# A change to a kernel

A Trainium2 kernel in raw Bass. Each change is traced through the code before it is run; then its result is given, and at the end why.

## The inputs

From the reference program:

~~~python
D_MODEL = 1024
BATCH = 1
SEQ = 256
DEPTH = 2
NUM_MIXERS = 4
RMS_EPS = 1e-6
ROPE_THETA = 500000.0
ATTN_BLOCK = 128
SSM_D_INNER = 2 * D_MODEL
SSM_HEAD_DIM = 64
SSM_N_HEADS = SSM_D_INNER // SSM_HEAD_DIM
SSM_D_STATE = 128
SSM_N_GROUPS = 8
SSM_CONV = 4
SSM_CHUNK = 128
SSM_BC_DIM = SSM_N_GROUPS * SSM_D_STATE
SSM_CONV_DIM = SSM_D_INNER + 2 * SSM_BC_DIM
SSM_IN_COLS = SSM_D_INNER + SSM_CONV_DIM + SSM_N_HEADS
SSM_DT_MIN = 0.001
SSM_DT_MAX = 0.1
MLA_N_HEADS = 16
MLA_Q_LORA = 3 * D_MODEL // 8
MLA_KV_LORA = D_MODEL // 4
MLA_NOPE_DIM = 128
MLA_ROPE_DIM = 64
MLA_V_DIM = 128
MLA_QK_DIM = MLA_NOPE_DIM + MLA_ROPE_DIM
MLA_WIDTH = MLA_N_HEADS * MLA_V_DIM
MLA_IN_COLS = MLA_Q_LORA + MLA_KV_LORA + MLA_ROPE_DIM + MLA_WIDTH
FOX_N_HEADS = 16
FOX_HEAD_DIM = 128
FOX_WIDTH = FOX_N_HEADS * FOX_HEAD_DIM
FOX_IN_COLS = 3 * FOX_WIDTH + FOX_N_HEADS + FOX_WIDTH
FOX_F_BIAS_MEAN = 3.0
DIL_CONFIGS = ((128, 1), (512, 4), (2048, 16))
DIL_N_HEADS = 8
DEPTH_2 = 1
def setup_inputs(seed=0):
    out = dict(first_inputs(seed))
    for name, value in second_inputs(seed + 1).items():
        if name != "x":
            out[name + "_2"] = value
    return out
def setup_inputs(seed=0):
    import zlib
    import numpy as np
    out = dict(_drawn_inputs(seed))
    spreads = {}
    factors = {'ssm_D': 5.974,
     'ssm_norm_w': 3.597,
     'mla_q_norm_w': 8.0,
     'mla_kv_norm_w': 8.0,
     'cmp_pos_k_2': 64.0,
     'cmp_pos_v_2': 23.49,
     'conv_b_2': 3.808,
     'conv_ln_g_2': 2.893,
     'conv_ln_b_2': 8.0,
     'b_conv_out_2': 4.987,
     'ffn_conv_b_2': 4.095,
     'g_ple_2': 21.632}
    for name, (base, spread) in spreads.items():
        noise = np.random.default_rng([zlib.crc32(name.encode()), seed]).standard_normal(out[name].shape)
        drawn = base * np.exp(spread * noise) if base else spread * noise
        out[name] = __import__('jax').numpy.asarray(drawn.astype(out[name].dtype))
    for name, factor in factors.items():
        out[name] = (out[name] * factor).astype(out[name].dtype)
    return out
~~~

## The kernel

This version passes the check below. Parts that the changes do not touch are left out, as marked.

~~~python
from contextlib import ExitStack
import numpy as np
import concourse.bass as bass
from concourse import mybir
P = 128
T = 256
TB = T // P
DM = 1024
KD = DM // P
EPS = 1e-6
SSM_DI, SSM_H, SSM_G, SSM_N = 2048, 32, 8, 128
SSM_PAIRS = SSM_DI // P
SSM_CT = (SSM_DI + 2 * SSM_G * SSM_N) // P
SSM_TAPS = 4
MLA_H, MLA_Q, MLA_KV, MLA_R, MLA_D = 16, 384, 256, 64, 128
NSA_G, NSA_J, NSA_D = 2, 4, 64
CMP_LEN, CMP_STRIDE, CMP_HID = 32, 16, 256
N_CMP = (T - CMP_LEN) // CMP_STRIDE + 1
CPAD = 32
NSA_UNITS = 16
GATES_BEFORE = [8, 9, 10, 11, 0, 1, 2, 3]
GATES_BETWEEN = [4, 5, 6, 12, 13, 14, 15, 7]
CONV_CT, CONV_TAPS = 4, 31
FF = 2816
KF = FF // P
FF_TAPS = 3
NEG = -1e30
MIX_TAPS = 5
NEWTON = 3
BLK = 8
SLAB = BLK * P
RAW_RING, PART_RING = 6, 6
PROJ_BANKS = 3
def weight_jobs():
    r = np.arange
    jobs = []
    def add(name, array, cols, consumer, kind="F", rows=None):
        jobs.append((name, array, np.asarray(cols), rows, kind, consumer))
    pad = lambda cols: np.concatenate([cols, np.full(P - len(cols), -1)])
    zero = SSM_DI
    add("dt", "ssm_in_w", pad(r(SSM_H) + 2 * SSM_DI + 2 * SSM_G * SSM_N), "dve")
    for c in range(SSM_CT):
        ch = conv_tile(c)
        add(f"xbc{c}", "ssm_in_w", zero + ch * P + r(P), "dve")
    for j in range(SSM_PAIRS):
        add(f"sz{j}", "ssm_in_w", j * P + r(P), "dve")
    for n in range(KD):
# ... lines 48 to 61 left out
    def head(h):
        add(f"kn{h}", "mla_ukv_w", h * 2 * P + r(P), "act")
        add(f"qn{h}", "mla_uq_w", h * 192 + r(P), "act")
# ... lines 65 to 74 left out
    def merge_gate(n):
        add(f"mg{n}", "w_in_2", merge0 + n * P + r(P), "dve")
# ... lines 77 to 117 left out
def conv_tile(c):
    return c + SSM_PAIRS if c < 16 else c - 16
K_OF = {"ssm_in_w": 8, "ssm_out_w": 16, "mla_in_w": 8, "mla_uq_w": 3, "mla_ukv_w": 2, "mla_out_w": 16,
        "w_in_2": 8, "w_cmp_k1_2": 16, "w_cmp_v1_2": 16, "w_cmp_k2_2": 2, "w_cmp_v2_2": 2, "w_conv_out_2": 4,
        "w_o_nsa_2": 4, "w_out_2": 8, "w_up_2": 8, "w_down_2": KF, "w_ple_gate_2": 8, "w_ple_2": 2}
class Job:
    def __init__(self, name, kind, kt, wide, block, out, consumer, used):
        self.name, self.kind, self.kt, self.wide, self.block, self.out = name, kind, kt, wide, block, out
        self.consumer, self.used = consumer, used
        self.n_out = TB if kind == "V" else 1
        self.blocks = kt * wide
        self.slab0, self.slab1 = block // BLK, (block + self.blocks - 1) // BLK
def plan():
# ... lines 131 to 134 left out
    for name, array, cols, _, kind, consumer in weight_jobs():
        kt, wide = K_OF[array], len(cols) // P
        if wide > 1 and block % wide:
            block += wide - block % wide
        j = jobs[name] = Job(name, kind, kt, wide, block, out, consumer, used[consumer])
# ... lines 140 to 147 left out
def vector_columns():
    at, c = {}, 0
    for name, n in [("norm0", 8), ("norm1", 8), ("final1", 8), ("sconv_w", SSM_CT * SSM_TAPS), ("sconv_b", SSM_CT),
                    ("ssm_d", 16), ("ssm_nw", 16), ("dt_bias", 1), ("a_log", 1), ("qnorm", 3), ("kvnorm", 2),
                    ("g_mix", 8), ("pos_k", 16), ("pos_v", 16), ("conv_w", CONV_CT * CONV_TAPS), ("conv_b", 4),
                    ("ln_g", 4), ("ln_b", 4), ("b_co", 8), ("g_ffn", 8), ("fconv_w", 2 * KF * FF_TAPS),
                    ("fconv_b", 2 * KF), ("g_ple", 8), ("g_final", 8)]:
        at[name] = c
        c += n
    return at, c
CONST_COLS = {"ident": 0, "swap": 128, "mask_s": 256, "mask_t": 384, "cmp_add": 768, "cmp_ok": 896,
              "cos": 1024, "sin": 1280}
N_CONST = 1536
def build(nc, slabs_dram, vec_dram, const_dram, x_dram, p_dram, out_dram):
    f32, f32r, bf16, i32 = mybir.dt.float32, mybir.dt.float32r, mybir.dt.bfloat16, mybir.dt.int32
    ALU, ACT, AX = mybir.AluOpType, mybir.ActivationFunctionType, mybir.AxisListType
# ... lines 164 to 166 left out
    with ctx:
        def sb(name, shape, dt=f32):
            return ctx.enter_context(nc.sbuf_tensor(name, shape, dt))
# ... lines 170 to 191 left out
        def v(name, i=0, rows=P):
            return vec[0:rows, VC[name] + i:VC[name] + i + 1]
# ... lines 194 to 197 left out
        def phase(start=0):
            cursor[0] = start
        def ar(name, shape, dt=f32):
            n = int(np.prod(shape)) * 4
            t = nc.alloc_sbuf_tensor_at(name, [P] + list(shape), dt, offset=base + cursor[0])
            cursor[0] += -(-n // 32) * 32
            assert cursor[0] <= arena_kb * 1024, (name, cursor[0])
            return t
        HEADS = 4
# ... lines 207 to 280 left out
        psum = [ctx.enter_context(nc.psum_tensor(f"ps{i}", [P, 512], f32)) for i in range(8)]
        PS_TR, PS_S, PS_Y, PS_M = psum[3], [psum[4], psum[5]], psum[6], psum[7]
        rstd = PS_M[:, T:2 * T]
        sems = {}
        def sem(name):
            if name not in sems:
                sems[name] = ctx.enter_context(nc.semaphore(name))
            return sems[name]
        def wait(eng, name, value):
            if value > 0:
                eng.wait_ge(sem(name), value)
        class Norm:
            count = squares = adds = scaled = parts = 0
            def __init__(self, src, kt, width, gain, ready, hi=None, lo=None, out=None, sqb=None, summed=False,
                         late=False, squared=True):
                self.src, self.kt, self.width, self.gain, self.ready = src, kt, width, gain, ready
                self.hi, self.lo, self.out, self.summed, self.late = hi, lo, out, summed, late
                self.sqb = sqb or (lambda k: sq[:, k, :])
                self.sum, self.col, self.root, self.rstd = sqsum[:, 0, :], 0, root, rstd
                self.i, self.spread, self.t0, self.a0 = Norm.count, Norm.count, Norm.squares, Norm.adds
                self.d0, self.p0 = Norm.scaled, Norm.parts
                self.left, self.read = Norm.scaled, Norm.count
                Norm.count += 1
                Norm.squares += kt if squared else 0
                Norm.adds += kt - 1 if summed and squared else 0
                Norm.scaled += 1 if late else kt
                Norm.parts += kt if hi else 0
        tile_of = lambda t: (lambda k: t[:, k, :])
        def evac(name):
            return lambda k: (f"{freed[jobs[f'{name}{k}'].out][0]}_evac", freed[jobs[f"{name}{k}"].out][1])
        into_u = dict(hi=tile_of(uh), lo=tile_of(ul), summed=True, late=True)
        n_ssm = Norm(tile_of(h), 8, DM, "norm0", lambda k: ("x_in", 16), **into_u)
        n_grp = []
        for g in range(SSM_G):
            n_grp.append(Norm((lambda k, g=g: gb[:, (2 * g + k) % 4, :]), 2, 256, ("ssm_nw", 2 * g),
                              (lambda k, g=g: ("gated", 2 * g + k + 1)),
                              (lambda k, g=g: ynh[:, 2 * g + k, :]), (lambda k, g=g: ynl[:, 2 * g + k, :]),
                              sqb=(lambda k, g=g: sq[:, (2 * g + k) % 8, :])))
        n_mla = Norm(tile_of(h), 8, DM, "norm1", evac("so"), **into_u)
        n_kv = Norm(tile_of(ckr), 2, MLA_KV, "kvnorm", evac("ckv"), tile_of(ckh), tile_of(ckl),
                    sqb=lambda k: sq[:, 4 + k, :])
        n_q = Norm(tile_of(cqr), 3, MLA_Q, "qnorm", evac("cq"), tile_of(cqh), tile_of(cql))
        n_fin1 = Norm(tile_of(h), 8, DM, "final1", evac("mo"), out=tile_of(h), summed=True, squared=False)
        n_mix = Norm(tile_of(h), 8, DM, None, evac("mo"), sqb=lambda k: sq[:, 2 * (k % 4):2 * (k % 4) + 2, :], **into_u)
        n_mix.sum, n_mix.col, n_mix.root, n_fin1.root = sqsum[:, 1, :], TB, late_tok, root1
        n_fin1.t0, n_fin1.a0, n_mix.left, n_mix.read = n_mix.t0, n_mix.a0, n_fin1.left, n_fin1.read
        n_mix.d0, n_fin1.d0 = n_fin1.d0, n_fin1.d0 + 1
        n_mix.spread, n_fin1.spread = n_fin1.i, n_mix.i
        n_fin1.rstd = PS_TR[:, T:2 * T]
        n_ln = Norm(tile_of(ccv), CONV_CT, CONV_CT * P, "ln_g", lambda k: ("ln_centred", 1), out=lambda k: sq[:, k, :],
                    sqb=lambda k: sq[:, 4 + k, :])
        n_ffn = Norm(tile_of(h), 8, DM, "g_ffn", evac("wo"), **into_u)
        n_ple = Norm(tile_of(h), 8, DM, "g_ple", evac("fd"), **into_u)
        n_fin2 = Norm(tile_of(h), 8, DM, "g_final", lambda k: ("ple_added", k + 1), out=tile_of(outb), summed=True)
        def gain(n, k):
            if n is n_mix:
                return gain12[:, k:k + 1]
            name, at = n.gain if isinstance(n.gain, tuple) else (n.gain, 0)
            return v(name, at + k)
        def rope_job(i):
            return f"qr{i - 1}" if i else "kr"
        block = ctx.enter_context(nc.Block())
        @block.sync
        def _(sp_):
            for s in range(n_slabs):
                if s == 1:
                    sp_.dma_start(vec[:], vec_dram).then_inc(sem("vec_in"), 16)
                    sp_.dma_start(h[:], x_dram).then_inc(sem("x_in"), 16)
                elif s == 2:
                    sp_.dma_start(cst[:], const_dram).then_inc(sem("const_in"), 16)
                wait(sp_, "wl_ready", s - RAW_RING + 1)
                sp_.dma_start(raw[:, s % RAW_RING, :], slabs_dram[s]).then_inc(sem(f"slab_in{s % RAW_RING}"), 16)
                if s == jobs["fg8"].slab0:
                    wait(sp_, "dve_evac", freed[jobs["wo7"].out][1])
                    sp_.dma_start(pin[:], p_dram).then_inc(sem("p_in"), 16)
            wait(sp_, "norm_scaled", n_fin2.d0 + 8)
            sp_.dma_start(out_dram, outb[:]).then_inc(sem("stored"), 16)
            sp_.wait_ge(sem("stored"), 16)
        @block.gpsimd
        def _(pool):
            for s in range(n_slabs):
                pool.wait_ge(sem("wh_ready"), s + 1)
                nc.gpsimd.tensor_tensor(wl[:, s % PART_RING, :], raw[:, s % RAW_RING, :],
                                        wh[:, s % PART_RING, :].bitcast(f32), ALU.subtract).then_inc(sem("wl_ready"), 1)
        @block.tensor
        def _(pe):
            seen = [0]
            def project(name, hi, lo, ready=None):
                j = jobs[name]
                for o in range(j.out, j.out + j.n_out):
                    if o >= PROJ_BANKS:
                        who, n = freed[o - PROJ_BANKS]
                        wait(pe, f"{who}_evac", n)
                outs = [psum[(j.out + t) % PROJ_BANKS] for t in range(j.n_out)]
                n_cols = j.wide * P
                for k in range(j.kt):
                    if ready:
                        ready(k)
                    b = j.block + k * j.wide
                    s = b // BLK
                    if s >= seen[0]:
                        pe.wait_ge(sem("wl_ready"), s + 1)
                        seen[0] = s + 1
                    c = (b % BLK) * P
                    w_h = wh[:, s % PART_RING, c:c + n_cols]
                    w_l = wl[:, s % PART_RING, c:c + n_cols]
                    for t, o in enumerate(outs):
                        first, last = k == 0, k == j.kt - 1
                        if j.kind == "F":
                            a_h, a_l = hi(k), lo(k)
                            res = o[:, 0:a_h.shape[-1]]
                            nc.tensor.matmul(res, w_h, a_h, start=first, stop=False)
                            nc.tensor.matmul(res, w_h, a_l, start=False, stop=False)
                            ins = nc.tensor.matmul(res, w_l, a_h, start=False, stop=last)
                        else:
                            rows = slice(t * P, (t + 1) * P)
                            a_h, a_l = hi(k)[:, rows], lo(k)[:, rows]
                            res = o[:, 0:n_cols]
                            nc.tensor.matmul(res, a_h, w_h, start=first, stop=False)
                            nc.tensor.matmul(res, a_h, w_l, start=False, stop=False)
                            ins = nc.tensor.matmul(res, a_l, w_h, start=False, stop=last)
                        if last:
                            ins.then_inc(sem("proj_done"), 1)
            def norm_sum(n):
                wait(pe, "norm_scaled", n.left)
                if n.summed:
                    pe.wait_ge(sem("sq_added"), n.a0 + n.kt - 1)
                for b in range(TB):
                    for k in range(1 if n.summed else n.kt):
                        if b == 0 and not n.summed:
                            wait(pe, "norm_sq", n.t0 + k + 1)
                        src, c = n.sum if n.summed else n.sqb(k), n.col + b
                        ins = nc.tensor.matmul(PS_M[:, c:c + 1], src[:, b * P:(b + 1) * P], ones[:, 0:1], start=k == 0,
                                               stop=n.summed or k == n.kt - 1)
                ins.then_inc(sem("norm_sum"), 1)
            def norm_spread(n):
                pe.wait_ge(sem("norm_root"), n.i + 1)
                for b in range(TB):
                    ins = nc.tensor.matmul(n.rstd[:, b * P:(b + 1) * P], n.root[:, b:b + 1].broadcast_to([P, P]), ident,
                                           start=True, stop=True)
                ins.then_inc(sem("norm_spread"), 1)
            def norm(n):
                norm_sum(n)
                norm_spread(n)
            def parts_ready(n):
                return lambda k: wait(pe, "norm_lo", n.p0 + k + 1)
            def parts_then_sum(*norms):
                def ready(k):
                    wait(pe, "norm_lo", norms[-1].p0 + k + 1)
                    if k == KD - 1:
                        for n in norms:
                            norm_sum(n)
                return ready
            u = lambda k: uh[:, k, :]
            u_lo = lambda k: ul[:, k, :]
            pe.wait_ge(sem("memset"), 2)
            project("dt", u, u_lo, parts_then_sum(n_ssm))
            for c in range(SSM_CT):
                project(f"xbc{c}", u, u_lo)
                if c == 0:
                    pe.wait_ge(sem("const_in"), 16)
                    norm_spread(n_ssm)
                if c == 9:
                    pe.wait_ge(sem("dt_scan"), 2)
                    pe.wait_ge(sem("masks"), 1)
                    for i, src in enumerate((dtT, acr)):
                        for b in range(TB):
                            o = PS_TR[:, (2 * i + b) * SSM_H:(2 * i + b + 1) * SSM_H]
                            ins = nc.tensor.transpose(o, src[0:SSM_H, b * P:(b + 1) * P], ident[0:SSM_H, 0:SSM_H])
                    ins.then_inc(sem("dt_tr"), 1)
            def x_transpose(j):
                wait(pe, "ssm_silu", 16 + j + 1)
                wait(pe, "xdt", j)
                if j == 0:
                    wait(pe, "dt_tok", 2)
                for b in range(TB):
                    ins = nc.tensor.transpose(PS_TR[:, b * P:(b + 1) * P], xs[:, j, b * P:(b + 1) * P], ident)
                ins.then_inc(sem("x_tr"), 1)
            def decay(hd):
                wait(pe, "decay_exp", hd - 1)
                o = PS_S[hd % 2][:, 0:3 * P]
                pick = sel[0:2 * SSM_H, hd:hd + 1].broadcast_to([2 * SSM_H, P])
                nc.tensor.matmul(o, pick, acp[0:2 * SSM_H, :], start=True, stop=False)
                nc.tensor.matmul(o, ident_b[:], mask_t[:], start=False, stop=True).then_inc(sem("decay"), 1)
            def cb_scores(g):
                wait(pe, "cb_evac", g)
                wait(pe, "norm_scaled", n_grp[g - 3].d0 + 2 if g >= 3 else 1)
                nc.tensor.matmul(PS_M[:, 0:T], bT[:, g, 0:P], cT[:, g, :], start=True, stop=True)
                nc.tensor.matmul(PS_M[:, T:T + P], bT[:, g, P:T], cT[:, g, P:T], start=True, stop=True,
                                 skip_group_check=True).then_inc(sem("cb"), 1)
            def head_out(hd):
                j, e = divmod(hd, 2)
                wait(pe, "decayed", hd + 1)
                wait(pe, "xdt", j + 1)
                if e == 0:
                    wait(pe, "y_read", j)
                o = PS_Y[64 * e:64 * e + 64, :]
                m = mb[:, hd % HEADS, :]
                nc.tensor.matmul(o[:, 0:T], xdt[:, j % 2, 0, e, :], m[:, 0:T], start=True, stop=False)
                nc.tensor.matmul(o[:, P:T], xdt[:, j % 2, 1, e, :], m[:, T:T + P], start=False, stop=True)\
                    .then_inc(sem("y"), 1)
            wait(pe, "decay_parts", 1)
            x_transpose(0)
            cb_scores(0)
            decay(0)
            decay(1)
            for j in range(SSM_PAIRS):
                project(f"sz{j}", u, u_lo)
                if j % 2 and j >= 3:
                    wait(pe, "cb_evac", min(SSM_G, (j + 3) // 2))
                    norm_sum(n_grp[(j - 3) // 2])
                if j + 1 < SSM_PAIRS:
                    x_transpose(j + 1)
                    decay(2 * j + 2)
                    decay(2 * j + 3)
                if j % 2 == 0 and j >= 4:
                    norm_spread(n_grp[(j - 4) // 2])
                head_out(2 * j)
                head_out(2 * j + 1)
                if j % 2 == 0 and j // 2 + 1 < SSM_G:
                    cb_scores(j // 2 + 1)
            def last_groups(k):
                if k == 1:
                    norm_spread(n_grp[6])
                elif k == 3:
                    norm_sum(n_grp[7])
                elif k == 12:
                    norm_spread(n_grp[7])
                wait(pe, "norm_lo", n_grp[0].p0 + k + 1)
            for n in range(KD):
                project(f"so{n}", tile_of(ynh), tile_of(ynl), last_groups if n == 0 else None)
            for i, n in enumerate(["ckv0", "ckv1", "cq0", "cq1", "cq2", "kr"]):
                project(n, u, u_lo, parts_then_sum(n_mla) if i == 0 else None)
                if n == "ckv1":
                    norm_spread(n_mla)
                elif n == "cq1":
                    norm_sum(n_kv)
                elif n == "cq2":
                    norm_spread(n_kv)
            norm_sum(n_q)
            def rope_swap(i):
                who, count = freed[jobs[rope_job(i)].out]
                pe.wait_ge(sem(f"{who}_evac"), count)
                wait(pe, "rope_swapped_read", i)
                if i == 0:
                    wait(pe, "xdt", 16)
                nc.tensor.matmul(PS_TR[:, 0:T], swap, rx[:, i % 2, :], start=True, stop=True)\
                    .then_inc(sem("rope_swap"), 1)
            rope_swap(0)
            for n in range(4):
                project(f"v{n}", tile_of(ckh), tile_of(ckl), parts_ready(n_kv) if n == 0 else None)
                if n == 0:
                    norm_spread(n_q)
            for i in range(8):
                project(f"qr{i}", tile_of(cqh), tile_of(cql), parts_ready(n_q) if i == 0 else None)
                if i:
                    rope_swap(i)
            rope_swap(8)
            def scores(hd):
                wait(pe, "act_evac", freed[jobs[f"qn{hd}"].out][1])
                wait(pe, "prob", hd - 1)
                o = PS_S[hd % 2]
                e, i = hd % 2, hd // 2
                rows = slice(64 * e, 64 * e + 64)
                if hd == 0:
                    wait(pe, "decay_exp", SSM_H)
                    wait(pe, "rope_out", 9)
                for b in range(TB):
                    cols = slice(0, P) if b == 0 else slice(P, 3 * P)
                    q_, nk = slice(b * P, (b + 1) * P), (b + 1) * P
                    nc.tensor.matmul(o[:, cols], qn[:, hd % 2, q_], kn[:, hd % 2, 0:nk], start=b == 0, stop=False,
                                     skip_group_check=True)
                    nc.tensor.matmul(o[:, cols], qr[rows, i, q_], kr[rows, 0:nk], start=False, stop=False,
                                     skip_group_check=True)
                    d = o[:, 0:P] if b == 0 else o[:, 2 * P:3 * P]
                    ins = nc.tensor.matmul(d, ident_b[:], mask_s[:], start=False, stop=True, skip_group_check=True)
                ins.then_inc(sem("score"), 1)
            def prob_transpose(hd):
                wait(pe, "prob_norm", hd + 1)
                wait(pe, "prob_tr_read", hd)
                if hd == 0:
                    wait(pe, "rope_swapped_read", 9)
                for c in range(3):
                    ins = nc.tensor.transpose(PS_TR[:, c * P:(c + 1) * P], pn[:, hd % 2, c * P:(c + 1) * P], ident)
                ins.then_inc(sem("prob_tr"), 1)
            def values(hd):
                wait(pe, "prob_tr_read", hd + 1)
                wait(pe, "att_read", hd)
                if hd == 0:
                    wait(pe, "y_read", 16)
                nc.tensor.matmul(PS_Y[:, 0:T], vn[:, 0, hd * P:(hd + 1) * P], pT[:, hd % 2, 0:T], start=True, stop=False)
                nc.tensor.matmul(PS_Y[:, P:T], vn[:, 1, hd * P:(hd + 1) * P], pT[:, hd % 2, T:T + P],
                                 start=False, stop=True).then_inc(sem("att"), 1)
            def head_proj(hd):
                project(f"kn{hd}", tile_of(ckh), tile_of(ckl))
                project(f"qn{hd}", tile_of(cqh), tile_of(cql))
            head_proj(0)
            scores(0)
            head_proj(1)
            scores(1)
            prob_transpose(0)
            for hd in range(MLA_H):
                if hd + 2 < MLA_H:
                    head_proj(hd + 2)
                if hd + 1 < MLA_H:
                    prob_transpose(hd + 1)
                project(f"mz{hd}", u, u_lo)
                if hd + 2 < MLA_H:
                    scores(hd + 2)
                values(hd)
            for n in range(KD):
                project(f"mo{n}", tile_of(ogh), tile_of(ogl), (lambda k: wait(pe, "att_lo", k + 1)) if n == 0 else None)
            for i in range(CONV_CT):
                project(f"cg{i}", u, u_lo, parts_then_sum(n_fin1, n_mix) if i == 0 else None)
                if i == 1:
                    norm_spread(n_mix)
                project(f"cv{i}", u, u_lo)
                if i == 1:
                    wait(pe, "prob_tr_read", MLA_H)
                    norm_spread(n_fin1)
            for n in ["kvc0", "kvc1", "nq0", "nq1", "nq2", "nq3", "ks", "kw", "vsw", "gates"] + \
                    [f"mg{n}" for n in GATES_BEFORE[0:2]]:
                project(n, u, u_lo)
            wait(pe, "norm_scaled", n_fin1.d0 + KD)
            wait(pe, "gates_sig", 1)
            for b in range(TB):
                ins = nc.tensor.transpose(PS_TR[:, b * P:(b + 1) * P], gT[:, b * P:(b + 1) * P], ident)
            ins.then_inc(sem("gates_tr"), 1)
            for s in "kv":
                project(f"h{s}", tile_of(cxh), tile_of(cxl), (lambda k: pe.wait_ge(sem("cmp_lo"), 1)) if s == "k" else None)
            for n in GATES_BEFORE[2:4]:
                project(f"mg{n}", u, u_lo)
            pe.wait_ge(sem("act_evac"), freed[jobs["hv"].out][1])
            pe.wait_ge(sem("gates_read"), 1)
            for n in range(2):
                ins = nc.tensor.transpose(PS_TR[:, n * P:(n + 1) * P], hg[:, n * P:(n + 1) * P], ident)
            ins.then_inc(sem("cmp_hid_tr"), 1)
            for i, s in enumerate("kv"):
                project(f"c{s}", (lambda k, i=i: hgh[:, k, 64 * i:64 * i + 64]), (lambda k, i=i: hgl[:, k, 64 * i:64 * i + 64]),
                        lambda k: pe.wait_ge(sem("cmp_hid_lo"), 1))
            for n in GATES_BEFORE[4:]:
                project(f"mg{n}", u, u_lo)
            pe.wait_ge(sem("act_evac"), freed[jobs["cv"].out][1])
            nc.tensor.transpose(PS_TR[:, 0:P], vcT[:, :], ident).then_inc(sem("vc_tr"), 1)
            pe.wait_ge(sem("conv_tap"), CONV_CT * (CONV_TAPS + 1))
            pe.wait_ge(sem("norm_scaled"), n_ln.left)
            for k in range(CONV_CT):
                ins = nc.tensor.matmul(PS_M[:, 0:T], ones[:], ccv[:, k, :], start=k == 0, stop=k == 3)
            ins.then_inc(sem("ln_sum"), 1)
            norm(n_ln)
            def cmp_scores(j):
                wait(pe, "cmp_read", j)
                pe.wait_ge(sem("norm_scaled"), n_ln.d0 + CONV_CT)
                for b in range(TB):
                    nc.tensor.matmul(PS_M[:, b * 64:b * 64 + 64], nq[:, j, b * P:(b + 1) * P], kcT[:], start=b == 0,
                                     stop=False, skip_group_check=True)
                nc.tensor.matmul(PS_M[:, 0:P], ident_b[:], cmp_add[:], start=False, stop=True,
                                 skip_group_check=True).then_inc(sem("cmp_score"), 1)
            def unit_scores(x):
                j, g, ty = x // 4, x // 2 % 2, x % 2
                wait(pe, "nprob", x - 1)
                if x == 0:
                    for n in ("nq3", "ks", "kw"):
                        wait(pe, "dve_evac", freed[jobs[n].out][1])
                if x == 0:
                    wait(pe, "prob", MLA_H)
                o, key, rows = PS_S[x % 2], (ksT, kwT)[ty], slice(64 * g, 64 * g + 64)
                for b in range(TB):
                    cols = slice(0, P) if b == 0 else slice(P, 3 * P)
                    nc.tensor.matmul(o[:, cols], nq[rows, j, b * P:(b + 1) * P], key[rows, 0:(b + 1) * P],
                                     start=b == 0, stop=False, skip_group_check=True)
                    d = o[:, 0:P] if b == 0 else o[:, 2 * P:3 * P]
                    ins = nc.tensor.matmul(d, ident_b[:], mask_s[:], start=False, stop=True, skip_group_check=True)
                ins.then_inc(sem("nscore"), 1)
            def unit_transpose(x):
                j, g, ty = x // 4, x // 2 % 2, x % 2
                wait(pe, "nprob_norm", x + 1)
                wait(pe, "nprob_tr_read", x)
                wait(pe, "cmp_tr_read", (x + 1) // 4)
                if x == 0:
                    wait(pe, "vc_read", 1)
                for c in range(3):
                    ins = nc.tensor.transpose(PS_TR[:, c * P:(c + 1) * P], npn[:, x % 2, c * P:(c + 1) * P], ident)
                ins.then_inc(sem("nprob_tr"), 1)
            def unit_accumulate(x):
                j, g, ty = x // 4, x // 2 % 2, x % 2
                wait(pe, "nprob_tr_read", x + 1)
                if x % 4 == 0:
                    wait(pe, "natt_lo", j)
                    wait(pe, "att_read", MLA_H)
                o = PS_Y[64 * g:64 * g + 64, :]
                vcol = slice(ty * P + 64 * g, ty * P + 64 * g + 64)
                nc.tensor.matmul(o[:, 0:T], vsw[:, 0, vcol], npT[:, x % 2, 0:T], start=ty == 0, stop=False,
                                 skip_group_check=True)
                nc.tensor.matmul(o[:, P:T], vsw[:, 1, vcol], npT[:, x % 2, T:T + P], start=False, stop=False,
                                 skip_group_check=True).then_inc(sem("nvalue"), 1)
            def cmp_transpose(j):
                wait(pe, "cmp_prob", j + 1)
                wait(pe, "nprob_tr_read", 4 * j + 3)
                nc.tensor.transpose(PS_TR[:, 0:P], cpn[:, :], ident).then_inc(sem("cmp_tr"), 1)
            def cmp_values(j):
                wait(pe, "cmp_tr_read", j + 1)
                for b in range(TB):
                    ins = nc.tensor.matmul(PS_Y[:, b * P:(b + 1) * P], vc[:, b, :], cpT[:], start=False, stop=b == 1,
                                           skip_group_check=True)
                ins.then_inc(sem("natt"), 1)
            unit_scores(0)
            unit_scores(1)
            unit_transpose(0)
            for x in range(NSA_UNITS):
                if x % 4 == 0:
                    cmp_scores(x // 4)
                if x + 2 < 16:
                    unit_scores(x + 2)
                if x % 2 == 0:
                    project(f"yb{x // 2}", tile_of(cnh), tile_of(cnl),
                            (lambda k: wait(pe, "conv_lo", k + 1)) if x == 0 else None)
                else:
                    project(f"mg{GATES_BETWEEN[x // 2]}", u, u_lo)
                if x % 4 == 2:
                    cmp_transpose(x // 4)
# ... lines 702 to 724 left out
        def _(act):
            split = [0]
            chain = [0]
            def link(ins):
                chain[0] += 1
                ins.then_inc(sem("act_chain"), 1)
                act.wait_ge(sem("act_chain"), chain[0])
            def feed(name):
                feed_slabs(min(jobs[name].slab0 + PART_RING - 1, n_slabs - 1))
            def feed_slabs(last):
                while split[0] <= last:
                    s = split[0]
                    act.wait_ge(sem(f"slab_in{s % RAW_RING}"), 16 * (s // RAW_RING + 1))
                    if s >= PART_RING:
                        act.wait_ge(sem("proj_done"), done_with[s - PART_RING])
                    nc.scalar.activation(wh[:, s % PART_RING, :], raw[:, s % RAW_RING, :], ACT.Copy)\
                        .then_inc(sem("wh_ready"), 1)
                    split[0] += 1
            def output(name, t=0):
                feed(name)
                o = jobs[name].out + t
                act.wait_ge(sem("proj_done"), o + 1)
                return psum[o % PROJ_BANKS]
            def square(n, k):
                wait(act, *n.ready(k))
                nc.scalar.activation(n.sqb(k), n.src(k), ACT.Square).then_inc(sem("norm_sq"), 1)
            def squares(n):
                for k in range(n.kt):
                    square(n, k)
            def square_and_high(n, k):
                wait(act, *n.ready(k))
                if n is n_mix:
                    if k >= 4:
                        act.wait_ge(sem("sq_added"), n.a0 + max(1, k - 4))
                    pair = n.sqb(k)
                    nc.scalar.activation(pair[:, 0, :], n.src(k), ACT.Square)
                    nc.scalar.activation(pair[:, 1, :], n.src(k), ACT.Square, scale=gain(n_fin1, k))\
                        .then_inc(sem("norm_sq"), 1)
                else:
                    nc.scalar.activation(n.sqb(k), n.src(k), ACT.Square).then_inc(sem("norm_sq"), 1)
                nc.scalar.activation(n.hi(k), n.src(k), ACT.Copy, scale=gain(n, k)).then_inc(sem("norm_hi"), 1)
            def feed_and_square(prefix, n):
                for k in range(KD):
                    feed(f"{prefix}{k}")
                    if k:
                        square_and_high(n, k - 1)
                square_and_high(n, KD - 1)
            def high_parts(n):
                for k in range(n.kt):
                    act.wait_ge(sem("norm_scaled"), n.d0 + k + 1)
                    nc.scalar.activation(n.hi(k), n.sqb(k), ACT.Copy).then_inc(sem("norm_hi"), 1)
# ... lines 776 to 794 left out
            def ssm_silu(c):
                act.wait_ge(sem("ssm_conv"), c + 1)
                dst = bT[:, c, :] if c < 8 else cT[:, c - 8, :] if c < 16 else xs[:, c - 16, :]
                nc.scalar.activation(dst, scv[:, c % 2, :], ACT.Silu, bias=v("sconv_b", c)).then_inc(sem("ssm_silu"), 1)
# ... lines 799 to 805 left out
            ssm_silu(SSM_CT - 1)
            def cb_evac(g):
                act.wait_ge(sem("cb"), g + 1)
                wait(act, "decayed", 4 * (g - 1))
                nc.scalar.activation(cbs[:, g % 2, :], PS_M[:, 0:3 * P], ACT.Copy).then_inc(sem("cb_evac"), 1)
            def decay_exp(hd):
                act.wait_ge(sem("decay"), hd + 1)
                wait(act, "decayed", hd - 1)
                o = PS_S[hd % 2]
                nc.scalar.activation(eb[:, hd % 2, 0:T], o[:, 0:T], ACT.Exp, bias=nacn[:, 0, hd:hd + 1])
                nc.scalar.activation(eb[:, hd % 2, T:T + P], o[:, T:T + P], ACT.Exp, bias=nacn[:, 1, hd:hd + 1])\
                    .then_inc(sem("decay_exp"), 1)
            feed("sz0")
            act.wait_ge(sem("dt_tok"), 2)
            act.wait_ge(sem("ssm_silu"), SSM_CT)
            cb_evac(0)
            decay_exp(0)
            decay_exp(1)
            for j in range(SSM_PAIRS):
                feed(f"sz{j}")
                if j % 2:
                    cb_evac((j + 1) // 2) if j + 1 < SSM_PAIRS else None
                act.wait_ge(sem("dve_evac"), freed[jobs[f"sz{j}"].out][1])
                wait(act, "z_gate", j)
                nc.scalar.activation(zb[:], szb[:, j % 2, :], ACT.Tanh, scale=0.5).then_inc(sem("z_tanh"), 1)
                if j + 1 < SSM_PAIRS:
                    decay_exp(2 * j + 2)
                    decay_exp(2 * j + 3)
                if j:
                    square(n_grp[(j - 1) // 2], (j - 1) % 2)
                if j % 2 == 0 and j >= 4:
                    high_parts(n_grp[(j - 4) // 2])
            feed("so0")
            square(n_grp[7], 1)
            high_parts(n_grp[6])
            high_parts(n_grp[7])
            feed_and_square("so", n_mla)
            feed("cq1")
# ... lines 844 to 857 left out
            def evac_head(hd):
                o = output(f"kn{hd}")
                wait(act, "score", hd - 1)
                nc.scalar.activation(kn[:, hd % 2, :], o[:, 0:T], ACT.Copy).then_inc(sem("act_evac"), 1)
                o = output(f"qn{hd}")
                nc.scalar.activation(qn[:, hd % 2, :], o[:, 0:T], ACT.Copy).then_inc(sem("act_evac"), 1)
            def prob(hd):
                act.wait_ge(sem("max"), hd + 1)
                wait(act, "prob_tr", hd - 1)
                o, s = PS_S[hd % 2], (MLA_D + MLA_R) ** -0.5
                for b, c in enumerate((slice(0, P), slice(P, 3 * P))):
                    ins = nc.scalar.activation(pn[:, hd % 2, c], o[:, c], ACT.Exp, bias=nm[:, hd % 2, b:b + 1], scale=s,
                                               accum_out=rs[:, hd % 2, b:b + 1])
                ins.then_inc(sem("prob"), 1)
            def prob_evac(hd):
                act.wait_ge(sem("prob_tr"), hd + 1)
                wait(act, "att", hd - 1)
                nc.scalar.activation(pT[:, hd % 2, :], PS_TR[:, 0:3 * P], ACT.Copy).then_inc(sem("prob_tr_read"), 1)
# ... lines 876 to 895 left out
            def scaled_output(name):
                feed(name)
                act.wait_ge(sem("dve_evac"), freed[jobs[name].out][1])
            def merge_gate(n):
                scaled_output(f"mg{n}")
                nc.scalar.activation(gm[:, n, :], gm[:, n, :], ACT.Sigmoid).then_inc(sem("merge_gate"), 1)
            def merge_gate_by_tanh(n):
                scaled_output(f"mg{n}")
                link(nc.scalar.activation(gm[:, n, :], gm[:, n, :], ACT.Tanh, scale=0.5))
                nc.scalar.activation(gm[:, n, :], gm[:, n, :], ACT.Copy, scale=0.5, bias=0.5)\
                    .then_inc(sem("merge_gate"), 1)
# ... lines 907 to 965 left out
            def nprob(x):
                act.wait_ge(sem("nmax"), x + 1)
                wait(act, "nprob_tr", x - 1)
                o = PS_S[x % 2]
                for b, c in enumerate((slice(0, P), slice(P, 3 * P))):
                    ins = nc.scalar.activation(npn[:, x % 2, c], o[:, c], ACT.Exp, bias=nnm[:, x % 2, b:b + 1],
                                               scale=NSA_D ** -0.5, accum_out=nrs[:, x % 2, b:b + 1])
                ins.then_inc(sem("nprob"), 1)
            def nprob_evac(x):
                act.wait_ge(sem("nprob_tr"), x + 1)
                wait(act, "nvalue", x - 1)
                nc.scalar.activation(npT[:, x % 2, :], PS_TR[:, 0:3 * P], ACT.Copy).then_inc(sem("nprob_tr_read"), 1)
# ... lines 978 to 1005 left out
            def ff_act(i):
                act.wait_ge(sem("ff_conv"), 2 * i + 1)
                wait(act, "ff_gated", i - 1)
                nc.scalar.activation(fge[:, i % 2, :], fcv[:, 2 * i % 4, :], ACT.Gelu_apprx_tanh, bias=v("fconv_b", 2 * i))\
                    .then_inc(sem("ff_gelu"), 1)
            def ff_high(i):
                act.wait_ge(sem("ff_gated"), i + 1)
                nc.scalar.activation(ffh[:, i, :], fgt[:, i % 2, :], ACT.Copy).then_inc(sem("ff_hi"), 1)
# ... lines 1014 to 1032 left out
        def _(dve):
            chain = [0]
            def link(ins):
                chain[0] += 1
                ins.then_inc(sem("dve_chain"), 1)
                dve.wait_ge(sem("dve_chain"), chain[0])
            def output(name, t=0):
                o = jobs[name].out + t
                dve.wait_ge(sem("proj_done"), o + 1)
                return psum[o % PROJ_BANKS]
            tt, ts, stt = nc.vector.tensor_tensor, nc.vector.tensor_scalar, nc.vector.scalar_tensor_tensor
            def scaled(n, k):
                dst = n.out(k) if n.out else n.sqb(k)
                stt(dst, n.src(k), gain(n, k), n.rstd, ALU.mult, ALU.mult).then_inc(sem("norm_scaled"), 1)
            def low_part(n, k):
                dve.wait_ge(sem("norm_hi"), n.p0 + k + 1)
                tt(n.lo(k), n.sqb(k), n.hi(k).bitcast(f32), ALU.subtract).then_inc(sem("norm_lo"), 1)
            def newton(dst):
                ts(dst.bitcast(i32), msq[:].bitcast(i32), -0.5, 1597463007.0, ALU.mult, ALU.add)
                link(ts(msq[:], msq[:], -0.5, None, ALU.mult))
                for i in range(NEWTON):
                    link(tt(step[:], dst, dst, ALU.mult))
                    link(tt(step[:], step[:], msq[:], ALU.mult))
                    ins = stt(dst, step[:], 1.5, dst, ALU.add, ALU.mult)
                    if i + 1 < NEWTON:
                        link(ins)
                return ins
            def inverse_root(n):
                dve.wait_ge(sem("norm_sum"), (n_mix if n is n_fin1 else n).i + 1)
                wait(dve, "norm_spread", n.read)
                sums = PS_M[:, n.col:n.col + TB]
# ... lines 1064 to 1074 left out
            def late_root(n):
                inverse_root(n)
                dve.wait_ge(sem("norm_spread"), n.spread + 1)
                nc.vector.tensor_copy(late[:], n.rstd).then_inc(sem("norm_scaled"), 1)
                dve.wait_ge(sem("norm_scaled"), n.d0 + 1)
            def take(name, dst):
                o = output(name)
                rows = dst.shape[0]
                tt(dst, o[0:rows, 0:T], late[0:rows, :], ALU.mult).then_inc(sem("dve_evac"), 1)
            def taken(name):
                dve.wait_ge(sem("dve_evac"), freed[jobs[name].out][1])
            def norm_tiles(n):
                dve.wait_ge(sem("norm_spread"), n.spread + 1)
                for k in range(n.kt):
                    scaled(n, k)
                    if not n.out and k >= 2:
                        low_part(n, k - 2)
                if not n.out:
                    for k in range(max(0, n.kt - 2), n.kt):
                        low_part(n, k)
            def norm(n):
                inverse_root(n)
                norm_tiles(n)
            def add_square(n, k):
                dve.wait_ge(sem("norm_sq"), n.t0 + k + 1)
                if k == 0:
                    return
                acc = sqsum[:] if n is n_mix else n.sum
                if k > 1:
                    dve.wait_ge(sem("sq_added"), n.a0 + k - 1)
                tt(acc, n.sqb(0) if k == 1 else acc, n.sqb(k), ALU.add).then_inc(sem("sq_added"), 1)
            def late_low(n, k):
                dve.wait_ge(sem("norm_hi"), n.p0 + k + 1)
                stt(n.lo(k), n.src(k), gain(n, k), n.hi(k).bitcast(f32), ALU.mult, ALU.subtract)\
                    .then_inc(sem("norm_lo"), 1)
# ... lines 1110 to 1119 left out
            H = slice(0, SSM_H)
# ... lines 1121 to 1123 left out
            link(ts(sp[H, 1, :], sp[H, 0, :], -1.0, None, ALU.mult))
            tt(sp[H, 1, :], sp[H, 0, :], sp[H, 1, :], ALU.min).then_inc(sem("dt_step"), 1)
            def take_xbc(c):
                wait(dve, "ssm_conv", c - 3)
                take(f"xbc{c}", sraw[:, c % 4, SSM_TAPS - 1:])
# ... lines 1129 to 1144 left out
            def conv(dst, src, taps, weight):
                for i in range(taps):
                    w = weight(i)
                    if i == 0:
                        ins = ts(dst, src(0), w, None, ALU.mult)
                    else:
                        ins = stt(dst, src(i), w, dst, ALU.mult, ALU.add)
                    if i + 1 < taps:
                        link(ins)
                return ins
# ... lines 1155 to 1175 left out
            def scale_x(j):
                dve.wait_ge(sem("x_tr"), j + 1)
                wait(dve, "y", 2 * (j - 1))
                src = PS_TR[:, 0:T].rearrange("p (b e d) -> p b e d", b=2, e=2)
                d = dtn[:, :, 2 * j:2 * j + 2].unsqueeze(3).broadcast_to([P, TB, 2, 64])
                tt(xdt[:, j % 2, :, :, :], src, d, ALU.mult).then_inc(sem("xdt"), 1)
            def decayed(hd):
                g = hd // 4
                dve.wait_ge(sem("decay_exp"), hd + 1)
                dve.wait_ge(sem("cb_evac"), g + 1)
                wait(dve, "y", hd - HEADS + 1)
                tt(mb[:, hd % HEADS, :], eb[:, hd % 2, :], cbs[:, g % 2, :], ALU.mult).then_inc(sem("decayed"), 1)
# ... lines 1188 to 1190 left out
            decayed(1)
            for j in range(SSM_PAIRS):
                wait(dve, "gated", j - 1)
                take(f"sz{j}", szb[:, j % 2, :])
                if j + 1 < SSM_PAIRS:
                    scale_x(j + 1)
                if j % 2 == 0 and j >= 4:
                    norm_tiles(n_grp[(j - 4) // 2])
                if j + 1 < SSM_PAIRS:
                    decayed(2 * j + 2)
                    decayed(2 * j + 3)
                if j % 2 and j >= 3:
                    inverse_root(n_grp[(j - 3) // 2])
                dve.wait_ge(sem("z_tanh"), j + 1)
                taken(f"sz{j}")
# ... lines 1206 to 1210 left out
                stt(gb[:, j % 4, :], yt[:], 0.5, szb[:, j % 2, :], ALU.mult, ALU.mult).then_inc(sem("gated"), 1)
            norm_tiles(n_grp[6])
            norm(n_grp[7])
            def add_to_residual(prefix, n):
                for k in range(KD):
                    o = output(f"{prefix}{k}")
                    tt(h[:, k, :], o[:, 0:T], h[:, k, :], ALU.add).then_inc(sem("dve_evac"), 1)
                    if k:
                        add_square(n, k - 1)
                        late_low(n, k - 1)
                add_square(n, KD - 1)
                late_low(n, KD - 1)
                if n is n_mix:
                    inverse_root(n_fin1)
                late_root(n)
            add_to_residual("so", n_mla)
            def rotate(i):
                dst = kr[:] if i == 0 else qr[:, i - 1, :]
                who, count = freed[jobs[rope_job(i)].out]
                dve.wait_ge(sem(f"{who}_evac"), count)
                wait(dve, "rope_out", i)
                tt(r2[:], rx[:, i % 2, :], cos, ALU.mult).then_inc(sem("rope_cos"), 1)
                dve.wait_ge(sem("rope_swap"), i + 1)
                tt(r1[:], PS_TR[:, 0:T], sin, ALU.mult).then_inc(sem("rope_swapped_read"), 1)
                dve.wait_ge(sem("rope_swapped_read"), i + 1)
                dve.wait_ge(sem("rope_cos"), i + 1)
                tt(dst, r1[:], r2[:], ALU.add).then_inc(sem("rope_out"), 1)
# ... lines 1238 to 1248 left out
            def row_max(bank, m, neg, i, scale, done):
                link(nc.vector.tensor_reduce(m[:, i % 2, 0:1], bank[:, 0:P], AX.X, ALU.max))
                link(nc.vector.tensor_reduce(m[:, i % 2, 1:2], bank[:, P:3 * P], AX.X, ALU.max))
                ts(neg[:, i % 2, :], m[:, i % 2, :], -scale, None, ALU.mult).then_inc(sem(done), 1)
            def mla_max(hd):
                dve.wait_ge(sem("score"), hd + 1)
                row_max(PS_S[hd % 2], mx, nm, hd, (MLA_D + MLA_R) ** -0.5, "max")
            def att_low(hd):
                dve.wait_ge(sem("att_hi"), hd + 1)
                tt(ogl[:, hd, :], ogt[:, hd % 2, :], ogh[:, hd, :].bitcast(f32), ALU.subtract).then_inc(sem("att_lo"), 1)
            def prob_scale(hd):
                dve.wait_ge(sem("prob"), hd + 1)
                link(nc.vector.reciprocal(rr[:, hd % 2, :], rs[:, hd % 2, :]))
                ts(pn[:, hd % 2, 0:P], pn[:, hd % 2, 0:P], rr[:, hd % 2, 0:1], None, ALU.mult)
                ts(pn[:, hd % 2, P:3 * P], pn[:, hd % 2, P:3 * P], rr[:, hd % 2, 1:2], None, ALU.mult)\
                    .then_inc(sem("prob_norm"), 1)
# ... lines 1265 to 1348 left out
            def take_gate(n):
                take(f"mg{n}", gm[:, n, :])
# ... lines 1351 to 1374 left out
            def nsa_max(x):
                dve.wait_ge(sem("nscore"), x + 1)
                row_max(PS_S[x % 2], nmx, nnm, x, NSA_D ** -0.5, "nmax")
            four = lambda t: t.rearrange("p (a c) -> p a c", c=CPAD)
            spread = lambda t: t.unsqueeze(2).broadcast_to([P, 4, CPAD])
            def nprob_scale(x):
                j, g, ty = x // 4, x // 2 % 2, x % 2
                dve.wait_ge(sem("nprob"), x + 1)
                link(nc.vector.reciprocal(nrr[:, x % 2, :], nrs[:, x % 2, :]))
                col = (1 + ty) * 8 + g * NSA_J + j
                link(tt(nrr[:, x % 2, :], nrr[:, x % 2, :], gates[:, :, col], ALU.mult))
                ts(npn[:, x % 2, 0:P], npn[:, x % 2, 0:P], nrr[:, x % 2, 0:1], None, ALU.mult)
                ts(npn[:, x % 2, P:3 * P], npn[:, x % 2, P:3 * P], nrr[:, x % 2, 1:2], None, ALU.mult)\
                    .then_inc(sem("nprob_norm"), 1)
# ... lines 1389 to 1425 left out
            def merge_low(n):
                dve.wait_ge(sem("merge_hi"), n + 1)
                tt(ml[:, n, :], mt[:, n, :], mh[:, n, :].bitcast(f32), ALU.subtract).then_inc(sem("merge_lo"), 1)
# ... lines 1429 to 1441 left out
            def take_ff(c):
                wait(dve, "ff_conv", c - 3)
                take(f"f{'gv'[c % 2]}{c // 2}", fraw[:, c % 4, FF_TAPS - 1:])
            take_ff(0)
            def ff_gate(i):
                dve.wait_ge(sem("ff_gelu"), i + 1)
                wait(dve, "ff_lo", i - 1)
                stt(fgt[:, i % 2, :], fcv[:, (2 * i + 1) % 4, :], v("fconv_b", 2 * i + 1), fge[:, i % 2, :],
                    ALU.add, ALU.mult).then_inc(sem("ff_gated"), 1)
            def ff_low(i):
                dve.wait_ge(sem("ff_hi"), i + 1)
                tt(ffl[:, i, :], fgt[:, i % 2, :], ffh[:, i, :].bitcast(f32), ALU.subtract).then_inc(sem("ff_lo"), 1)
# ... lines 1454 to 1482 left out
def arena_base(nc, kb):
    return nc.sbuf_base - kb * 1024
# ... lines 1485 to 1525 left out
    def put(name, a):
        a = np.asarray(a).reshape(-1, P)
        vec[:, VC[name]:VC[name] + a.shape[0]] = a.T
# ... lines 1529 to 1555 left out
def feature_major(a):
    a = np.asarray(a)
    return np.ascontiguousarray(a.T.reshape(-1, P, T).transpose(1, 0, 2))
def kernel(**inputs):
# ... lines 1560 to 1569 left out
    aps = [nc.dram_tensor(n, a.shape, mybir.dt.from_np(a.dtype), kind="ExternalInput").ap() for n, a in arrays.items()]
    out = nc.dram_tensor("out_fm", (P, KD, T), mybir.dt.float32, kind="ExternalOutput").ap()
# ... lines 1572 to 1576 left out
~~~

## The check

Each version is built for the chip and then run in the instruction-level simulator with its race detector on. The run must end, and the outputs must be finite and agree with the reference within bounds. A version can fail by a data race, a semaphore race, a deadlock, NaN or inf, wrong values, a read of memory that it has not written, or a refusal by the build. The simulator fills memory that was never written with NaN and refuses most reads of bytes that still belong to an earlier tile.

## Change 1, to the kernel above

~~~diff
--- before.py
+++ after.py
@@ -486,19 +486,19 @@
             decay(1)
             for j in range(SSM_PAIRS):
                 project(f"sz{j}", u, u_lo)
-                if j % 2 and j >= 3:
-                    wait(pe, "cb_evac", min(SSM_G, (j + 3) // 2))
-                    norm_sum(n_grp[(j - 3) // 2])
+                if j % 2 and j + 1 < SSM_PAIRS:
+                    cb_scores((j + 1) // 2)
                 if j + 1 < SSM_PAIRS:
                     x_transpose(j + 1)
                     decay(2 * j + 2)
                     decay(2 * j + 3)
+                if j % 2 and j >= 3:
+                    wait(pe, "cb_evac", min(SSM_G, (j + 3) // 2))
+                    norm_sum(n_grp[(j - 3) // 2])
                 if j % 2 == 0 and j >= 4:
                     norm_spread(n_grp[(j - 4) // 2])
                 head_out(2 * j)
                 head_out(2 * j + 1)
-                if j % 2 == 0 and j // 2 + 1 < SSM_G:
-                    cb_scores(j // 2 + 1)
             def last_groups(k):
                 if k == 1:
                     norm_spread(n_grp[6])
~~~

### Trace

1. The diff has three parts, all on the TensorE queue in the `SSM_PAIRS` loop.
   - Added before `x_transpose(j + 1)`: at odd j below 15, `cb_scores((j + 1) // 2)`. It touches PS_M columns 0:384, bT, cT, `cb`, `cb_evac`, `norm_scaled`.
   - Moved below the decays: the wait on `cb_evac` and `norm_sum(n_grp[(j - 3) // 2])`. These touch PS_M columns 0 and 1, sq, ones, `norm_scaled`, `norm_sq`, `norm_sum`.
   - Removed after `head_out`: at even j, `cb_scores(j // 2 + 1)`.

2. Are all groups still issued once, in order? Before, j=0,2,...,12 gave g=1..7. Now j=1 gives 1, j=3 gives 2, j=5 gives 3, j=13 gives 7, and j=15 is excluded. With `cb_scores(0)` ahead of the loop, `cb` still reaches 8, and g+1 means group g.

3. What is the PS_M order on the queue? Before, j=4 issued spread(0), cb(3), and j=5 issued sum(1). Now j=4 issues spread(0), then j=5 issues cb(3), sum(1). At j=3 the order is cb(2), sum(0); at j=13 it is cb(7), sum(5) after spread(4) at j=12. The sequence spread(g-3), cb(g), sum(g-2) is unchanged; only transposes, decays and projections move around it.

4. Can cb(3) overwrite rstd or sums still being read? At j=5 it waits `norm_scaled` for `n_grp[0].d0 + 2`, so both `scaled` reads of group 0's rstd are done. `inverse_root` partly lies in left-out lines, but spread(0) waits `norm_root`, whose value derives from the sums. For g=1 and 2 no group norm has used the bank, and the threshold 1 orders the late copy of n_ssm's rstd. This closes by `n_grp[g - 3].d0 + 2 if g >= 3 else 1`.

5. Can sum(1) hit PS_M while ScalarE reads it? The moved block keeps `wait(pe, "cb_evac", min(SSM_G, (j + 3) // 2))`: at j=5 that is 4, meaning evacuations 0..3. At j=3 it is 3, at j=13 it is 8, at j=15 min(8, 9)=8. The Trainium skill's PSUM page makes two engines in one bank and quadrant a collision even at different columns, so this wait matters, and it still directly precedes the write.

6. Did x_transpose or decay lean on the wait that moved behind them? `x_transpose` waits `xdt` j, covering VectorE's PS_TR read, and its `ssm_silu` count for the input. `decay(hd)` waits `decay_exp` at hd-1, covering head hd-2's read of the same PS_S bank. At j=5, decay(12) needs 11 and decay(13) needs 12. Both close on their own lines.

7. Does the later cb deadlock the start? ScalarE at j=1 does `feed("sz1")`, then `cb_evac(1)`, needing `cb` 2. TensorE reaches cb(1) after sz1 and j=0's head_out(0) and head_out(1), which need decayed 2, made from cb_evac(0) and decay_exp(0), (1), and xdt 1, made from x_transpose(0). ScalarE's j=0 tanh and decay_exp(2), (3) need sz0 and decay(2), (3), all issued. The cb(1) wait, `cb_evac` 1, is met before the loop.

8. A middle trip: ScalarE at j=5 stands in cb_evac(3), wanting `cb` 4 and decayed 8. TensorE must finish j=4: head_out(8), (9) need decayed 10, issued by VectorE at j=3 with cb_evac 3. spread(0) needs inverse_root at VectorE j=3, whose sum(0) at TensorE j=3 follows decay(8), (9), needing only decay_exp 7 and 8 from ScalarE j=2. cb(3) needs norm_scaled of group 0: VectorE j=4 does scale_x(5), whose x_tr precedes spread(0), then both `scaled` calls before any norm_hi wait for this two-tile group. No cycle.

9. Then VectorE at j=5 does decayed(12), (13), needing cb_evac 4 and decay_exp 14, before `inverse_root(n_grp[1])`. The moved sum(1) comes after decay(13), so no producer waits on it. Its squares are issued by ScalarE at j=3 and j=4, the last after gated 4 from VectorE j=3.

10. Feeding: feed("sz5") runs before cb_evac(3) and reaches slab0+5, waiting, besides `slab_in`, only on slab0-1's consumer, sz4 or earlier, already passed by TensorE. The slab plan is partly left out, but that bound comes from `slab0 + PART_RING - 1`.

11. The last trip: j=15 has no cb, transpose or decay; sum(6) waits cb_evac 8, given by cb_evac(7) at ScalarE j=13. spread(6) and sum(7) follow in `last_groups`, unaltered.

12. Accumulation flags: both cb matmuls use `start=True`, and sums open with `start=k == 0`. No partial group stays open across another's start, because each block completes its groups before the next writes PS_M.

13. No fault was found. The riskiest access is cb(g) over rstd and sums, closed by its `norm_scaled` wait; the following sum is closed by `cb_evac`. The per-bank order is preserved and waits resolve, so a pass is forecast.

Verdict before the run: it passes the check (chance of passing: 94 in 100).

### Result

The version passed the check.

## Why change 1 passed

A near version deadlocked:

~~~text
DeadlockException: Deadlock detected!
simulate(): machine quiescent with 26 timeline(s) still parked — deadlock:
  core 0 I-11394: parked on SemWait { wait: SyncWait { sync_type: semaphore, id: 132, ant_name: Some("decay_exp"), wait_mode: sem_ge_imm, wait_value: Some(5), wait_reg: None }, receive_overhead_ns: 11 }
  core 0 I-2195: parked on SemWait { wait: SyncWait { sync_type: semaphore, id: 132, ant_name: Some("decay_exp"), wait_mode: sem_ge_imm, wait_value: Some(5), wait_reg: None }, receive_overhead_ns: 29 }
[cut]
~~~

From that version to this one:

~~~diff
--- before.py
+++ after.py
@@ -487,11 +487,13 @@
             for j in range(SSM_PAIRS):
                 project(f"sz{j}", u, u_lo)
-                if j % 2 and j >= 3:
-                    wait(pe, "cb_evac", min(SSM_G, (j + 3) // 2))
-                    norm_sum(n_grp[(j - 3) // 2])
+                if j % 2 and j + 1 < SSM_PAIRS:
+                    cb_scores((j + 1) // 2)
                 if j + 1 < SSM_PAIRS:
                     x_transpose(j + 1)
                     decay(2 * j + 2)
                     decay(2 * j + 3)
+                if j % 2 and j >= 3:
+                    wait(pe, "cb_evac", min(SSM_G, (j + 3) // 2))
+                    norm_sum(n_grp[(j - 3) // 2])
                 if j % 2 == 0 and j >= 4:
                     norm_spread(n_grp[(j - 4) // 2])
~~~

The place most easily broken is the supply of `cb`. With the call after `head_out` removed, groups 1 to 7 come only from `cb_scores((j + 1) // 2)` at odd j below 15, before the decays. ScalarE at j=1 runs `cb_evac(1)`, which waits for `cb` 2, ahead of `decay_exp(4)`. TensorE reaches `cb_scores(1)` after `project("sz1")`; its own waits, `cb_evac` 1 and `norm_scaled` 1, are already met.

By the diff, the near version has neither this call nor the removed one, so `cb` stays at 1. ScalarE then stops in `cb_evac(1)` with `decay_exp` at 4. VectorE's `decayed(4)` needs `decay_exp` 5, and so does TensorE's `decay(6)` at j=2. The message shows two waits for 5; it names no engines, so this pairing is likely, and the parked `cb` wait would lie in the cut part.

The deciding rule, from the code: a semaphore wait is met only if some issued instruction supplies the count. PS_M stays safe because TensorE still issues the scores, sums and spreads to it in the same order, the `norm_scaled` wait still precedes each score, and the moved `cb_evac` wait still directly precedes `norm_sum`.

The trace in hindsight. The forecast was right. Steps 2 and 7 decided it: all eight groups are still issued, and `cb` 2 arrives before `cb_evac(1)` blocks anything for good. Steps 3 to 5 closed the PS_M hazards. Step 4 leans on the partly left-out `inverse_root`, and step 10 on the left-out slab plan; the pass settles both doubts for the simulator, not for a chip.

To carry over. When a call that feeds a semaphore is moved within a loop, count its increments over the whole loop and check that each one is issued before the consumer's queue blocks work the issuer needs.
